# A change to a kernel

A Trainium2 kernel in raw Bass. Each change is traced through the code before it is run; then its result is given, and at the end why.

## The inputs

From the reference program:

~~~python
D_MODEL = 1024
BATCH = 1
SEQ = 512
DEPTH = 2
HEAD_DIM = 64
N_HEADS = D_MODEL // HEAD_DIM
N_MIXERS = 4
GROUP_HEADS = N_HEADS // N_MIXERS
GROUP_WIDTH = GROUP_HEADS * HEAD_DIM
D_FF = 4 * D_MODEL
NORM_EPS = 1e-6
Q_BLOCK = 128
NEG_INF = -1e30
FORCE = 1e30
TINY = 1e-30
N_BUCKETS = 32
MAX_DISTANCE = 128
N_BIAS_HEADS = 3 * GROUP_HEADS
MOBA_BLOCK = 256
MOBA_TOPK = 3
MOBA_Q_CHUNK = 64
NSA_KV_DIM = HEAD_DIM
CMP_LEN = 32
CMP_STRIDE = 16
CMP_HIDDEN = 256
SLC_LEN = 64
SLC_TOPN = 4
WINDOW = 512
DIFF_HALF = HEAD_DIM // 2
SPLIT_SIZES = ((GROUP_WIDTH,) * 3
               + (GROUP_WIDTH,) * 3
               + (GROUP_WIDTH,)
               + (NSA_KV_DIM,) * 6
               + (3 * GROUP_HEADS,)
               + (GROUP_WIDTH,) * 3)
D_IN = sum(SPLIT_SIZES)
D_FF_2 = 2816
D_POOL = 256
POOL_WINDOWS = (2, 4, 8, 16)
POOL_GROUP = D_POOL // len(POOL_WINDOWS)
D_CONV = 256
CONV_WIDTH = 3
NA_HEADS = 8
NA_HEAD_DIM = 64
D_NA = NA_HEADS * NA_HEAD_DIM
def setup_inputs(seed=0):
    out = dict(first_inputs(seed))
    for name, value in second_inputs(seed + 1).items():
        if name != "x":
            out[name + "_2"] = value
    return out
def setup_inputs(seed=0):
    import zlib
    import numpy as np
    out = dict(_drawn_inputs(seed))
    spreads = {}
    factors = {'cmp_pos_k': 23.094,
     'cmp_pos_v': 3.044,
     'diff_lambda': 15.2,
     'pool_scale_2': 3.249,
     'rpb_2': 64.0}
    for name, (base, spread) in spreads.items():
        noise = np.random.default_rng([zlib.crc32(name.encode()), seed]).standard_normal(out[name].shape)
        drawn = base * np.exp(spread * noise) if base else spread * noise
        out[name] = jnp.asarray(drawn.astype(out[name].dtype))
    for name, factor in factors.items():
        out[name] = (out[name] * factor).astype(out[name].dtype)
    return out
~~~

## The kernel

This version passes the check below. Parts that the changes do not touch are left out, as marked.

~~~python
import math
from collections import namedtuple
from contextlib import ExitStack
import numpy as np
import concourse.bass as bass
from concourse import mybir
ALU = mybir.AluOpType
ACT = mybir.ActivationFunctionType
AX = mybir.AxisListType
F32 = mybir.dt.float32
F32R = mybir.dt.float32r
P = 128
DEPTH = 2
SEQ = 512
D_MODEL = 1024
NT = SEQ // P
NC = D_MODEL // P
HEAD = 64
# ... lines 19 to 33 left out
DIFF_HALF = HEAD // 2
# ... lines 35 to 51 left out
PART = 8
# ... lines 53 to 55 left out
SLOTS = 4
BLOCKS_AT = 12 * SEQ
PIECE = NC * P
R_ATT, R_OUT = 8, NC // SLOTS
R_UP, R_DOWN = PART // SLOTS, NC // SLOTS
ROUND_OUT = R_ATT
ROUND_MLP = ROUND_OUT + R_OUT
# ... lines 63 to 65 left out
ROUNDS_FFN = sum(R_GU) + len(PARTS2) * R_DOWN
ROUND_NA = ROUNDS_FFN
NA_PIECES = 3 * NA_PAIRS + 8
ROUND_OUT2 = ROUND_NA + NA_PIECES // SLOTS
ROUND_FFN2 = ROUND_OUT2 + R_OUT
ROUNDS2 = ROUND_FFN2 + ROUNDS_FFN
ROUND_B2 = DEPTH * ROUNDS1
GP_SETUP = NC // 2
GP_MLP = 12 + NC
# ... lines 75 to 77 left out
GP_NA = GP_FFN
# ... lines 79 to 82 left out
SPLITS1, SPLITS2 = 1, 4
SPLIT_B2 = DEPTH * SPLITS1 + 1
# ... lines 85 to 99 left out
STATS = 8
# ... lines 101 to 103 left out
A_AT = {name: n for n, name in enumerate(A_ORDER)}
# ... lines 105 to 155 left out
    at, out = 0, {}
# ... lines 157 to 165 left out
def emit(nc, x_in, weights, const_in, bucket_in, par1_in, par2_in, table_in, rpb_in, out):
    with ExitStack() as ctx:
        def sb(name, shape, dtype=F32):
            return ctx.enter_context(nc.sbuf_tensor(name, shape, dtype))
        def sem(name):
            return ctx.enter_context(nc.semaphore(name))
        bias_rows = nc.dram_tensor("bias_rows", (12, SEQ + P), F32, kind="Internal").ap()
        bias_scratch = nc.dram_tensor("bias_scratch", (12, P, SEQ + P), F32, kind="Internal").ap()
        xT = sb("xT", [P, NC, SEQ])
# ... lines 175 to 177 left out
        opH = sb("opH", [P, NC, SEQ], F32R)
        opL = sb("opL", [P, NC, SEQ], F32R)
        wraw = sb("wraw", [P, SLOTS, PIECE])
        wH = sb("wH", [P, SLOTS, PIECE], F32R)
        wL = sb("wL", [P, SLOTS, PIECE], F32R)
# ... lines 183 to 188 left out
        with ExitStack() as blocks_ctx:
            blocks_ctx.enter_context(nc.sbuf_tensor("below_blocks", [P, BLOCKS_AT], F32))
            blk = blocks_ctx.enter_context(nc.sbuf_tensor("blk", [P, CMP_LEN, 2 * HEAD], F32R))
            blkH, blkL = blk[:, :, 0:HEAD], blk[:, :, HEAD:2 * HEAD]
        with ExitStack() as scaled_ctx:
            scaled_ctx.enter_context(nc.sbuf_tensor("below_scaled", [P, 16 * SEQ], F32))
            scaledL = scaled_ctx.enter_context(nc.sbuf_tensor("scaledL", [P, NC, SEQ], F32R))
        big = sb("big", [P, 32 * SEQ])
        rows = sb("rows", [P, 2, SEQ])
# ... lines 198 to 202 left out
        with ExitStack() as centre_ctx:
            centre = centre_ctx.enter_context(nc.sbuf_tensor("centre", [P, SEQ], F32R))
# ... lines 205 to 211 left out
        ident, ones = c("ident"), c("ones")
# ... lines 213 to 275 left out
        chunk_squares = space[:, 28:30, :]
        stat = rows[:, 1, :]
        square_sum, variance = space[:, 30, :], space[:, 31, :]
# ... lines 279 to 293 left out
        eps_norm, eps_ln, one_col = bit(1), bit(1), bit(1)
# ... lines 295 to 302 left out
        def bank(name):
            return ctx.enter_context(nc.psum_tensor(name, [P, SEQ], F32))
        acc = [bank("acc0"), bank("acc1")]
        scp = [bank("score0"), bank("score1")]
        trp = [bank("trans0"), bank("trans1")]
        outp, spare = bank("outp"), bank("spare")
        w_loaded = [sem(f"w_loaded{s}") for s in range(SLOTS)]
        pieces_done, half_streamed = sem("pieces_done"), sem("half_streamed")
        evacuated = [sem("evacuated0"), sem("evacuated1")]
# ... lines 312 to 315 left out
        split_done, high_done = sem("split_done"), sem("high_done")
        op_raw, op_hi, op_lo = sem("op_raw"), sem("op_hi"), sem("op_lo")
        plain_hi, plain_lo = sem("plain_hi"), sem("plain_lo")
        gate_scaled, block_sums, blocks_rounded = sem("gate_scaled"), sem("block_sums"), sem("blocks_rounded")
        plain_hi_read, plain_lo_read = sem("plain_hi_read"), sem("plain_lo_read")
        x_stat_ready = sem("x_stat_ready")
# ... lines 322 to 329 stand in the diff
        pe_end, act_end, dve_end, pool_end = sem("pe_end"), sem("act_end"), sem("dve_end"), sem("pool_end")
        x_turned, vec_ready, vec_copied, tab_set = (sem("x_turned"), sem("vec_ready"), sem("vec_copied"),
                                                            sem("tab_set"))
# ... lines 333 to 336 left out
        ln_summed, ln_squared, ln_var, ln_rstd, ln_scaled = (
            sem("ln_summed"), sem("ln_squared"), sem("ln_var"), sem("ln_rstd"), sem("ln_scaled"))
# ... lines 339 to 341 left out
        bias_loaded = [None if a is None else sem(f"bias_loaded{n}") for n, a in enumerate(stage_bias)]
# ... lines 343 to 365 left out
        def settle(eng, *waits):
            waits = [(s, eng.compute_val(value)) for s, value in waits]
            eng.wait_ge(const_loaded, 16)
            for s, value in waits:
                eng.wait_ge(s, value)
# ... lines 371 to 374 left out
        out_banks = [acc + trp, [spare, outp, scp[1], scp[0]]]
        def out_rows(half, t):
            return big[:, (2 * t + half) * SEQ:(2 * t + half + 1) * SEQ]
        def x_bank(t, half):
            return (acc, trp)[t % 2][half]
        def x_part(a, t, half):
# ... lines 381 to 386 stand in the diff
            return bank[:, :].rearrange("p (k s) -> p k s", k=SLOTS)
        @block.sync
        def _(sp):
            first = CONST["neg_rows"][1]
            sp.dma_start(const[:, 0:first], const_in[:, 0:first]).then_inc(const_loaded, 16)
            def piece(offset, width, slot, split):
                if split is not None:
                    sp.wait_ge(split_done, split)
                sp.dma_start(wraw[:, slot, 0:width], bass.AP(weights.tensor, offset, [[width, P], [1, width]])
                             ).then_inc(w_loaded[slot], 16)
            size = P * PIECE
            for t in range(NT):
                if t < SLOTS - 1:
                    piece(t * size, PIECE, t, None)
                sp.dma_start(big[:, t * D_MODEL:(t + 1) * D_MODEL], x_in[t * P:(t + 1) * P, :]).then_inc(x_loaded[t], 16)
# ... lines 402 to 435 left out
            for half, t, copied in [(0, t, (out_copied[0], t + 1)) for t in range(NT)] + [
# ... lines 437 to 439 left out
                cols = slice(half * SEQ, (half + 1) * SEQ)
# ... lines 441 to 443 left out
        def _(pe):
            def product(slot, rnd, accum, n=NC, hi=opH, lo=opL, ready=None):
                pe.wait_ge(split_done, rnd * SLOTS + slot + 1)
                for k in range(n):
                    if ready is not None:
                        pe.wait_ge(*ready(k))
                    w = slice(k * P, (k + 1) * P)
                    pe.matmul(accum[:, :], wH[:, slot, w], hi[:, k, :], start=k == 0, stop=False)
                    pe.matmul(accum[:, :], wH[:, slot, w], lo[:, k, :], start=False, stop=False)
                    mm = pe.matmul(accum[:, :], wL[:, slot, w], hi[:, k, :], start=False, stop=k == n - 1)
                mm.then_inc(pieces_done, 1)
# ... lines 455 to 464 left out
            def first_groups(n, rnd, gp, banks):
                for j in range(2):
                    pe.wait_ge(evacuated[j], gp)
                pe.wait_ge(split_done, rnd * SLOTS + len(banks))
                for k in range(NC):
                    pe.wait_ge(op_hi, n * NC + (k + 1))
                    w = slice(k * P, (k + 1) * P)
                    for j, bank in enumerate(banks):
                        pe.matmul(bank[:, :], wH[:, j, w], opH[:, k, :], start=k == 0, stop=False)
                        pe.matmul(bank[:, :], wL[:, j, w], opH[:, k, :], start=False, stop=False)
                for j, bank in enumerate(banks):
                    for k in range(NC):
                        pe.wait_ge(op_lo, n * NC + (k + 1))
                        mm = pe.matmul(bank[:, :], wH[:, j, k * P:(k + 1) * P], opL[:, k, :],
                                       start=False, stop=k == NC - 1)
                    mm.then_inc(pieces_done, 1)
            def plain_groups(layer, gp):
                rnd, banks, gate = layer * ROUNDS1, acc + trp, A_AT["g"]
# ... lines 483 to 485 left out
                for k in range(NC):
                    pe.wait_ge(plain_hi, layer * NC + (k + 1))
                    w = slice(k * P, (k + 1) * P)
                    for j in (2, 0, 1):
                        if k == 0:
                            pe.wait_ge(split_done, rnd * SLOTS + (j + 1))
                            if j < 2:
                                pe.wait_ge(evacuated[j], gp)
                        pe.matmul(banks[j][:, :], wH[:, j, w], opH[:, k, :], start=k == 0, stop=False)
                        pe.matmul(banks[j][:, :], wL[:, j, w], opH[:, k, :], start=False, stop=False)
                    if k == (SLOTS + 1 if layer == 0 else SLOTS):
                        pe.wait_ge(*((x_stat_ready, 1) if layer == 0 else (stat_ready, 2 * layer)))
                        pe.matmul(scp[0][:, :], ones, stat, start=True, stop=True).then_inc(summed, 1)
# ... lines 499 to 502 left out
                for j in range(gate + 1):
                    for k in range(NC):
                        pe.wait_ge(plain_lo, layer * NC + (k + 1))
                        mm = pe.matmul(banks[j][:, :], wH[:, j, k * P:(k + 1) * P], opL[:, k, :],
                                       start=False, stop=k == NC - 1)
                        if k == NC - 1:
# ... lines 509 to 514 stand in the diff
                pe.wait_ge(split_done, rnd * SLOTS + (slot + 1))
                for k in range(n):
                    w = slice(k * P, (k + 1) * P)
                    pe.matmul(accum, wH[:, slot, w], hi[:, k, :], start=k == 0, stop=False)
                    pe.matmul(accum, wH[:, slot, w], lo[:, k, :], start=False, stop=False)
                    pe.matmul(accum, wL[:, slot, w], hi[:, k, :], start=False, stop=False)
                    if d == 2 and k == n - 4:
                        pe.wait_ge(evacuated[0], gp + 1)
                        pe.matmul(scp[0][:, :], ones, xT[:, 0, :], start=True, stop=True).then_inc(centre_summed, 1)
                if d == 2:
                    pe.wait_ge(centre_ready, m + 1)
                    pe.matmul(scp[1][:, :], share[:, :], centre[:, :], start=True, stop=True
                              ).then_inc(centre_out, 1)
                pe.matmul(accum, share[:, :], centre[:, :], start=False, stop=True).then_inc(pieces_done, 1)
# ... lines 529 to 535 stand in the diff
                keep_warm(rnd, 3)
                pe.wait_ge(last_squared, last)
                pe.matmul(scp[0][:, :], ones, last_square, start=False, stop=True).then_inc(summed, 1)
                keep_warm(rnd, 13)
                finish(pe, pe_end)
# ... lines 541 to 551 stand in the diff
                    pass
            def half_of(a, hh):
                return a[HEAD * hh:HEAD * (hh + 1)]
            def q_tile(hh, t, q=qT):
# ... lines 556 to 562 left out
            def attention(layer):
                at = layer * MAPS1
                done, gp = layer * (ROUNDS1 * SLOTS), layer * GPS1 + GP_SETUP
                def open_piece(name):
                    m = A_BANK[name]
                    pe.wait_ge(evacuated[m % 2], gp + m // 2)
                    pe.wait_ge(split_done, done + (A_AT[name] + 1))
# ... lines 570 to 800 left out
            def neighbourhood(layer):
# ... lines 802 to 804 left out
                gp = layer * GPS2 + (GP_B2 + GP_NA)
# ... lines 806 to 857 left out
                for i in range(2):
                    settle(pe, (pooled, layer * 2 + i + 1))
                    for g in range(2):
                        mm = pe.matmul(half_of(scp[i], g)[:, :], half_of(p2("pool_w"), g)[:, i * HEAD:(i + 1) * HEAD],
                                       half_of(side[:, i, :], g), start=True, stop=True)
                    mm.then_inc(pool_mm, 1)
                finish(pe, pe_end)
# ... lines 865 to 872 stand in the diff
                        for d in range(NC):
                            if d < 2:
                                group(d, rounds + r_gu, gps + n, n, hidH, hidL,
                                      (lambda k: (hid_ready, hids + k + 1)) if d == 0 else None)
                            else:
                                centred_group(d, rounds + r_gu, gps + n, n, hidH, hidL, m)
                    else:
                        down(rounds + r_gu, gps + n, hids, n)
                    rounds, gps, hids = rounds + r_gu + R_DOWN, gps + n + NC // 2, hids + n
            def turn_x(t):
                pe.wait_ge(x_loaded[t], 16)
                for k in range(NC):
                    half = k // SLOTS
                    if t >= 2 and k % SLOTS == 0:
                        pe.wait_ge(evacuated[half], t - 1)
# ... lines 888 to 904 left out
            for layer in range(DEPTH):
                stage = layer * STAGES1 + 1
                attention(layer)
                rounds, gps = layer * ROUNDS1 + ROUND_MLP, layer * GPS1 + (GP_SETUP + GP_MLP)
# ... lines 909 to 916 left out
                with pe.Fori(1, PARTS1) as part:
                    rounds = layer * ROUNDS1 + part * R_PART1 + ROUND_MLP
                    gps = layer * GPS1 + part * GP_PART1 + (GP_SETUP + GP_MLP)
# ... lines 920 to 926 left out
            for layer in range(DEPTH):
                stage = layer * STAGES2 + ST_B2
                rounds, gps = layer * ROUNDS2 + ROUND_B2, layer * GPS2 + GP_B2
# ... lines 930 to 940 left out
            for k in range(NC):
                half = k // SLOTS
# ... lines 943 to 949 left out
        def _(act):
            def copy(to, src, scale=1.0):
                return act.activation(to, src, ACT.Copy, scale=scale)
            def power(rs, src, scale, eps, n_ready):
                act.activation(rs, src, ACT.Ln, scale=scale, bias=eps)
                act.drain()
                act.activation(rs, rs, ACT.Exp, scale=-0.5).then_inc(n_ready, 1)
            def op_high(src, k, n=None):
# ... lines 958 to 961 left out
                copy(opH[:, k, :], src[:, k, :]).then_inc(op_hi, 1)
            def norm(n):
                act.wait_ge(summed, n + 1)
                power(rows[:, 0, :], scp[0][:, :], 1.0 / D_MODEL, eps_norm, rstd_ready)
            def norm_high(at, to):
                for k in range(NC):
                    op_high(to, k, at)
            def centred_squares(m, gp, rounds):
                def next_high(d):
                    rnd, slot = rounds + d // SLOTS, d % SLOTS
                    act.wait_ge(w_loaded[slot], rnd * 16 + 32)
                    act.wait_ge(pieces_done, rnd * SLOTS + (slot + 1))
                    copy(wH[:, slot, :], wraw[:, slot, :]).then_inc(next_rounded, 1)
                next_high(0)
                next_high(1)
                act.wait_ge(centre_summed, m + 1)
# ... lines 978 to 1004 stand in the diff
                finish(act, act_end)
            def load_t5(to, head, heads, loaded):
                act.dma_start(to, bass.AP(bias_scratch.tensor, head * (P * (SEQ + P)) + (P - 1),
# ... lines 1008 to 1012 left out
            def attention(layer):
                at = layer * MAPS1
                done = layer * (ROUNDS1 * SLOTS)
                def high_for(n):
# ... lines 1017 to 1019 left out
                    copy(wH[:, slot, :], wraw[:, slot, :]).then_inc(high_done, 1)
                def out_of(name):
                    m = A_BANK[name]
                    act.wait_ge(pieces_done, done + (A_AT[name] + 1))
                    scale = 1.0
                    if name[0] == "v":
                        to = vT
                    elif name[0] in "qk":
                        core = int(name[1])
                        to = cores[core]["qk".index(name[0])]
                        if name[0] == "q":
                            scale = (DIFF_HALF if core in (2, 3) else HEAD) ** -0.5
                    elif name[0] == "p":
                        to, scale = side[:, 4 + int(name[1]), :], HEAD ** -0.5
# ... lines 1034 to 1060 left out
                act.activation(gates, outp[:, :].rearrange("p (t g) -> p t g", t=NT)[:, :, 0:12], ACT.Exp,
                               scale=-1.0).then_inc(gate_exp, 1)
# ... lines 1063 to 1081 left out
                act.activation(gt[:, :, 0:N_CMP], gt[:, :, 0:N_CMP], ACT.Exp,
                               scale=-2.0 * math.sqrt(2.0 / math.pi)).then_inc(hid_exp, 1)
# ... lines 1084 to 1193 left out
                gps = layer * GPS1 + (GP_SETUP + 12 + NC // 2)
# ... lines 1195 to 1205 left out
            def neighbourhood(layer):
                mb = layer * (2 * NA_UNITS) + DEPTH * MAPS1
                tb = layer * (2 * NA_UNITS) + DEPTH * TRS1
                def out_of(n):
# ... lines 1210 to 1212 left out
                    src, done = (outp if n == 2 else acc[n % 2])[:, :], evacuated[n % 2]
# ... lines 1214 to 1227 left out
                def exponential(u):
                    width = NA_KEYS[u % NT]
                    for hh in range(2):
# ... lines 1231 to 1234 left out
                        act.activation(prob[:, m % 4, 0:width], score[:, hh, 0:width], ACT.Exp,
                                       bias=negmax[:, m % STATS:m % STATS + 1], scale=-1.0,
# ... lines 1237 to 1261 left out
            def ffn(stage, rounds, count, m, at, which):
                def gate(r, j, src):
                    settle(act, (pieces_done, r * SLOTS + rounds * SLOTS + 2 * j + 1),
                           *[(evacuated[1], r * 2 + count)][j:])
                    act.activation(evac[:, j, :], src[:, :], ACT.Silu).then_inc(evacuated[0], 1)
                    act.drain().then_inc(silu_ready, 1)
                act.preload_act_table(ACT.Silu)
                for part, (r_gu, n) in enumerate(zip(R_GU, PARTS2)):
                    if part == 0:
                        for j, src in enumerate((acc[0], trp[0])):
                            gate(0, j, src)
                    with act.Fori(1 if part == 0 else 0, r_gu) as r:
                        for j in range(2):
                            gate(r, j, acc[0])
                    rounds, count = rounds + r_gu + R_DOWN, count + n + NC // 2
                act.preload_act_table_set("natural_log_exp_and_others")
                centred_squares(m, count - NC // 2, rounds - R_DOWN)
                layer_norm(m, at, which)
            def load_par1(layer):
                act.dma_start(par1[:, :], par1_in[bass.ds(layer, 1)].rearrange("o p n -> p (o n)")
                              ).then_inc(par_loaded, 16)
            def plain_high(k):
                act.activation(opH[:, k, :], xT[:, k, :], ACT.Copy, scale=p1("norm_attn")[:, k:k + 1]
                               ).then_inc(plain_hi, 1)
# ... lines 1286 to 1291 left out
            copy(tab33[N_BUCKETS:N_BUCKETS + 1, :], c("neg_rows")[N_BUCKETS:N_BUCKETS + 1, :]).then_inc(tab_set, 1)
            for t in range(NT):
                act.wait_ge(x_turned, 2 * t + 1)
                copy(x_part(xT, t, 0), by_chunk(x_bank(t, 0))).then_inc(evacuated[0], 1)
# ... lines 1296 to 1300 left out
                act.activation(x_part(squares, t, 0), x_part(xT, t, 0), ACT.Square).then_inc(squared, 1)
# ... lines 1302 to 1313 left out
            for layer in range(DEPTH):
# ... lines 1315 to 1322 left out
                with act.Fori(0, PARTS1) as part:
                    gps = layer * GPS1 + part * GP_PART1 + (GP_SETUP + GP_MLP)
# ... lines 1325 to 1332 left out
                else:
                    settle(act, (evacuated[1], layer * GPS1 + (GPS1 + GP_SETUP)))
                    act.activation(last_square, xT[:, NC - 1, :], ACT.Square).then_inc(last_squared, 1)
# ... lines 1336 to 1340 left out
            for layer in range(DEPTH):
# ... lines 1342 to 1351 left out
                neighbourhood(layer)
                begin(act, stage + ST_OUT2)
                for k in range(NC):
                    op_high(mixT, k)
                centred_squares(layer * 3 + 1, layer * GPS2 + (GP_B2 + GP_OUT2),
                                layer * ROUNDS2 + (ROUND_B2 + ROUND_OUT2))
                layer_norm(layer * 3 + 1, layer * SPLITS2 + (SPLIT_B2 + 2), 1)
                ffn(stage + ST_FFN2, layer * ROUNDS2 + (ROUND_B2 + ROUND_FFN2), layer * GPS2 + (GP_B2 + GP_FFN2),
                    layer * 3 + 2, layer * SPLITS2 + (SPLIT_B2 + 3), 2)
            for t in (2, 3):
                act.wait_ge(out_turned, NT + t + 1)
                copy(out_rows(1, t), out_banks[1][t][:, :]).then_inc(out_copied[2], 1)
        @block.vector
        def _(dve):
            def split(rnd, slot):
                dve.wait_ge(w_loaded[slot], rnd * 16 + 32)
                dve.wait_ge(pieces_done, rnd * SLOTS + slot + 1)
                split_piece(slot)
# ... lines 1370 to 1372 left out
            def low_part(slot):
                dve.drain()
                dve.tensor_tensor(wL[:, slot, :], wraw[:, slot, :], wH[:, slot, :].bitcast(F32), ALU.subtract
                                  ).then_inc(split_done, 1)
            def low_parts(src, n, first=0, last=NC):
                for k in range(first, last):
# ... lines 1379 to 1382 left out
                    dve.tensor_tensor(opL[:, k, :], src[:, k, :], opH[:, k, :].bitcast(F32), ALU.subtract
                                      ).then_inc(op_lo, 1)
# ... lines 1385 to 1389 left out
            def plain_low(n, k):
                dve.wait_ge(plain_hi, n * NC + (k + 1))
                dve.scalar_tensor_tensor(opL[:, k, :], xT[:, k, :], p1("norm_attn")[:, k:k + 1],
                                         opH[:, k, :].bitcast(F32), ALU.mult, ALU.subtract).then_inc(plain_lo, 1)
            def scaled_out(layer, name):
                n = A_AT[name]
                dve.wait_ge(pieces_done, layer * (ROUNDS1 * SLOTS) + (n + 1))
                dve.tensor_tensor(side[:, n, :], (acc + trp)[n][:, :], rows[:, 0, :], ALU.mult
                                  ).then_inc(evacuated[n % 2], 1)
            def add_out_plain(rounds, n):
                for j in range(NC):
                    add_tile(rounds, j // SLOTS, j % SLOTS, None)
                    if j > 0:
# ... lines 1403 to 1416 stand in the diff
                        dve.wait_ge(centre_out, m + 1)
# ... lines 1418 to 1458 stand in the diff
                            dve.wait_ge(out_turned, half * NT + t + 1)
                            dve.tensor_copy(out_rows(half, t), out_banks[half][t][:, :]).then_inc(out_copied[half], 1)
                    return
                for k in range(NC):
                    settle(dve, (op_hi, at * NC + k + 1))
                    dve.scalar_tensor_tensor(opL[:, k, :], xT[:, k, :], biases[k], opH[:, k, :].bitcast(F32),
                                             ALU.add, ALU.subtract).then_inc(op_lo, 1)
# ... lines 1466 to 1470 left out
            def attention(layer):
                at = layer * MAPS1
                gp = layer * GPS1 + GP_SETUP
# ... lines 1474 to 1744 left out
            def neighbourhood(layer):
                mb = layer * (2 * NA_UNITS) + DEPTH * MAPS1
                tb = layer * (2 * NA_UNITS) + DEPTH * TRS1
                gp = layer * GPS2 + (GP_B2 + GP_NA)
# ... lines 1749 to 1753 left out
                def add_bias(u):
# ... lines 1755 to 1757 left out
                    bias = (first_bias, inner_bias, last_bias)[part]
# ... lines 1759 to 1820 left out
            def add_tile(rounds, r, j, scale):
# ... lines 1822 to 1824 left out
                if scale is None:
                    ins = dve.tensor_tensor(x, acc[j % 2][:, :], x, ALU.add)
                else:
                    ins = dve.scalar_tensor_tensor(x, x, scale, acc[j % 2][:, :], ALU.mult, ALU.add)
# ... lines 1829 to 1841 left out
            def ffn(stage, rounds, silu, m, which, at, par_at=None):
                def hidden(r, j, src):
# ... lines 1844 to 1846 left out
                    dve.scalar_tensor_tensor(raw[:, j, :], src[:, :], 0.5, evac[:, j, :], ALU.mult,
                                             ALU.mult).then_inc(evacuated[1], 1)
# ... lines 1849 to 1854 left out
                for part, (r_gu, n) in enumerate(zip(R_GU, PARTS2)):
# ... lines 1856 to 1858 left out
                    with dve.Fori(1 if part == 0 else 0, r_gu) as r:
                        for j in range(2):
                            hidden(r, j, acc[1])
                    if part < len(PARTS2) - 1:
                        add_out(rounds + r_gu, ALPHA if part == 0 else None)
                    else:
                        add_centred(rounds + r_gu, m, None)
# ... lines 1866 to 1873 stand in the diff
            dve.memset(eps_ln, LN_EPS)
            dve.memset(one_col, 1.0)
            dve.memset(vc_diag[:, :], 0.0)
# ... lines 1877 to 1879 left out
            for t in range(NT):
                if t < SLOTS - 1:
                    dve.wait_ge(w_loaded[t], 16)
                    split_piece(t)
                dve.wait_ge(x_turned, 2 * t + 2)
                dve.tensor_copy(x_part(xT, t, 1), by_chunk(x_bank(t, 1))).then_inc(evacuated[1], 1)
            dve.wait_ge(w_loaded[SLOTS - 1], 16)
# ... lines 1887 to 1929 left out
            for layer in range(DEPTH):
                stage = layer * STAGES2 + ST_B2
                ffn(stage + ST_FFN1, layer * ROUNDS2 + ROUND_B2, layer * (2 * sum(PARTS2)),
                    layer * 3, 0, layer * SPLITS2 + SPLIT_B2, layer * 16 + 16 * (DEPTH + 2))
                begin(dve, stage + ST_NA)
                neighbourhood(layer)
                begin(dve, stage + ST_OUT2)
                low_parts(mixT, layer * SPLITS2 + (SPLIT_B2 + 1))
# ... lines 1938 to 1944 stand in the diff
        @block.gpsimd
        def _(pool):
            def add_squares(layer, gp):
                for k in range(NC if layer < DEPTH - 1 else NC - 1):
                    settle(pool, (evacuated[k % 2], gp + (k // 2 + 1)))
                    pool.drain()
                    to = stat if k == 0 else chunk_squares[:, k % 2, :]
# ... lines 1952 to 1966 left out
            def window_means(i):
# ... lines 1968 to 1976 left out
                at, done = 0, 0
# ... lines 1978 to 2003 left out
            for layer in range(DEPTH):
# ... lines 2005 to 2032 left out
                gps = layer * GPS1 + GP_SETUP
# ... lines 2034 to 2043 left out
            for layer in range(DEPTH):
                stage = layer * STAGES2 + ST_B2
                gps = layer * GPS2 + GP_B2
# ... lines 2047 to 2050 left out
                gp = layer * GPS2 + (GP_B2 + GP_NA)
# ... lines 2052 to 2117 left out
    at = np.concatenate([[0], np.cumsum(sizes)]).tolist()
# ... lines 2119 to 2124 left out
        both = np.concatenate([g[n][l].reshape(CMP_LEN, HEAD, CMP_HIDDEN).transpose(1, 0, 2)
                               for n in ("cmp_k_w1", "cmp_v_w1")], 0)
# ... lines 2127 to 2197 left out
        at = (RPB_PAD - 1 + (np.arange(NA_HEADS) * RPB_H * RPB_W)[None, :, None, None]
              + ((GRID_H - 1 - row)[:, None, None, None] + np.arange(GRID_H)[None, None, :, None]) * RPB_W
              - col[:, None, None, None] + np.arange(NA_REACH)[None, None, None, :])
# ... lines 2201 to 2229 left out
~~~

## The check

Each version is built for the chip and then run in the instruction-level simulator with its race detector on. The run must end, and the outputs must be finite and agree with the reference within bounds. A version can fail by a data race, a semaphore race, a deadlock, NaN or inf, wrong values, a read of memory that it has not written, or a refusal by the build. The simulator fills memory that was never written with NaN and refuses most reads of bytes that still belong to an earlier tile. The race detector takes semaphore waits and drains, with what follows from them, as order. Queue order serves between TensorE's matmuls and transposes, except in the row-tile case below; on another engine it does not order a compute instruction's write after an earlier compute instruction's read, whatever the distance. It also counts as data races, when nothing orders them, two engines on one PSUM bank and 32-partition quadrant, reads included; two matmuls from different row tiles of one tiling mode into one bank and quadrant; and two Pool instructions in which different Q7 cores both read or both write the same 16 partitions, the cores being counted from each operand's start partition. A wait on an engine's compute instruction covers its earlier compute instructions. Most reads of SBUF or PSUM bytes last written under another tensor's name are refused, padding included.

## Change 1, to the kernel above

~~~diff
--- before.py
+++ after.py
@@ -322,8 +322,8 @@
         last_squared, next_rounded = sem("last_squared"), sem("next_rounded")
         centre_summed, centre_ready, centre_out, first_centred = (
             sem("centre_summed"), sem("centre_ready"), sem("centre_out"), sem("first_centred"))
-        squares_added, ln_total, mean_squared, var_ready = (
-            sem("squares_added"), sem("ln_total"), sem("mean_squared"), sem("var_ready"))
+        squares_added, half_added, tail_squared, mean_squared, var_ready = (
+            sem("squares_added"), sem("half_added"), sem("tail_squared"), sem("mean_squared"), sem("var_ready"))
         hid_ready, relu_ready = sem("hid_ready"), sem("relu_ready")
         bias_stored = [sem(f"bias_stored{n}") for n in range(3)]
         rows_stored, t5_loaded, stored = sem("rows_stored"), sem("t5_loaded"), sem("stored")
@@ -381,6 +381,8 @@
             return a[:, half * SLOTS:(half + 1) * SLOTS, t * P:(t + 1) * P]
         diagonal = [(slice(HEAD * kv, HEAD * (kv + 1)), slice(CMP_PAD * kv, CMP_PAD * kv + N_CMP))
                     for kv in range(2)]
+        halves = (slice(0, SEQ // 2), slice(SEQ // 2, SEQ))
+        var_banks = (scp[1], spare)
         def by_key(bank, n):
             return bank[:, 0:n * P].rearrange("p (j s) -> p j s", s=P)
         def by_chunk(bank):
@@ -509,6 +511,28 @@
                             mm.then_inc(pieces_done, 1)
                         elif j == gate:
                             mm.then_inc(plain_lo_read, 1)
+            def four_groups(n, rnd, gp):
+                banks = acc + trp
+                for j in range(2):
+                    pe.wait_ge(evacuated[j], gp)
+                pe.wait_ge(split_done, rnd * SLOTS + (SLOTS - 1))
+                for k in range(NC):
+                    pe.wait_ge(op_hi, n * NC + (k + 1))
+                    w = slice(k * P, (k + 1) * P)
+                    for j in range(SLOTS - 1):
+                        pe.matmul(banks[j][:, :], wH[:, j, w], opH[:, k, :], start=k == 0, stop=False)
+                        pe.matmul(banks[j][:, :], wL[:, j, w], opH[:, k, :], start=False, stop=False)
+                pe.wait_ge(split_done, rnd * SLOTS + SLOTS)
+                for k in range(NC):
+                    w = slice(k * P, (k + 1) * P)
+                    pe.matmul(trp[1][:, :], wH[:, SLOTS - 1, w], opH[:, k, :], start=k == 0, stop=False)
+                    pe.matmul(trp[1][:, :], wL[:, SLOTS - 1, w], opH[:, k, :], start=False, stop=False)
+                for j, bank in enumerate(banks):
+                    for k in range(NC):
+                        pe.wait_ge(op_lo, n * NC + (k + 1))
+                        mm = pe.matmul(bank[:, :], wH[:, j, k * P:(k + 1) * P], opL[:, k, :],
+                                       start=False, stop=k == NC - 1)
+                    mm.then_inc(pieces_done, 1)
             def centred_group(d, rounds, gp, n, hi, lo, m):
                 rnd, slot, accum = rounds + d // SLOTS, d % SLOTS, acc[d % 2][:, :]
                 pe.wait_ge(evacuated[d % 2], gp + d // 2)
@@ -529,7 +553,7 @@
             def keep_warm(rnd, count):
                 pe.wait_ge(split_done, rnd * SLOTS + 1)
                 for _ in range(count):
-                    pe.matmul(spare[:, :], wH[:, 0, 0:P], wH[:, 0, 0:SEQ], start=True, stop=True)
+                    pe.matmul(outp[:, :], wH[:, 0, 0:P], wH[:, 0, 0:SEQ], start=True, stop=True)
             def norm(n, last, rnd):
                 settle(pe, (stat_ready, n))
                 pe.matmul(scp[0][:, :], ones, stat, start=True, stop=False)
@@ -541,11 +565,17 @@
             def layer_norm(m, rnd, gp):
                 settle(pe, (ln_stat_ready, m + 1))
                 pe.matmul(scp[0][:, :], ones, stat, start=True, stop=False)
-                settle(pe, (evacuated[1], gp + NC // 2))
-                pe.matmul(scp[0][:, :], ones, xT[:, NC - 1, :], start=False, stop=True).then_inc(ln_summed, 1)
-                settle(pe, (ln_total, m + 1))
-                pe.matmul(scp[1][:, :], ones, square_sum, start=True, stop=True).then_inc(ln_var, 1)
-                keep_warm(rnd, 13)
+                for half, added in zip(halves, ((half_added, m + 1), (evacuated[1], gp + NC // 2))):
+                    settle(pe, added)
+                    mm = pe.matmul(scp[0][:, half], ones, xT[:, NC - 1, half], start=False, stop=half is halves[1])
+                mm.then_inc(ln_summed, 1)
+                pe.wait_ge(squares_added, (m + 1) * (NC - 1))
+                for n, (half, bank) in enumerate(zip(halves, var_banks)):
+                    pe.matmul(bank[:, half], ones, square_sum[:, half], start=True, stop=False)
+                    pe.wait_ge(tail_squared, 2 * m + (n + 1))
+                    pe.matmul(bank[:, half], ones, chunk_squares[:, (NC - 1) % 2, half], start=False, stop=True
+                              ).then_inc(ln_var, 1)
+                keep_warm(rnd, 9)
                 finish(pe, pe_end)
             def rest_of(fill):
                 for _ in fill:
@@ -865,8 +895,7 @@
             def ffn(split, rounds, gps, hids, m):
                 for part, (r_gu, n) in enumerate(zip(R_GU, PARTS2)):
                     if part == 0:
-                        first_groups(split, rounds, gps, acc + trp[0:1])
-                        product(SLOTS - 1, rounds, trp[1])
+                        four_groups(split, rounds, gps)
                     with pe.Fori(1 if part == 0 else 0, r_gu) as r:
                         four(r + rounds, r * 2 + gps)
                     if part == len(PARTS2) - 1:
@@ -978,27 +1007,44 @@
                 copy(centre[:, :], scp[0][:, :], -1.0 / P).then_inc(centre_ready, 1)
                 next_high(2)
                 for k in range(NC):
-                    if 3 <= k < NC - 1:
+                    if 3 <= k < NC - 2:
                         next_high(k)
                     if k < 2:
                         act.wait_ge(first_centred, m + 1)
+                    elif k == NC - 1:
+                        act.wait_ge(squares_added, m * (NC - 1) + (k - 1))
+                        for half, added in zip(halves, ((half_added, m + 1), (evacuated[1], gp + NC // 2))):
+                            settle(act, added)
+                            act.activation(chunk_squares[:, k % 2, half], xT[:, k, half], ACT.Square
+                                           ).then_inc(tail_squared, 1)
+                        if m < 3 * DEPTH - 1:
+                            next_high(NC - 1)
+                        break
                     else:
                         settle(act, (evacuated[k % 2], gp + (k // 2 + 1)), (squares_added, m * (NC - 1) + (k - 1)))
                     act.activation(chunk_squares[:, k % 2, :], xT[:, k, :], ACT.Square).then_inc(ln_squared, 1)
+                    if k == NC - 2:
+                        next_high(k)
             def layer_norm(m, at, which):
                 act.wait_ge(ln_summed, m + 1)
-                act.activation(variance, scp[0][:, :], ACT.Square, scale=1.0 / D_MODEL).then_inc(mean_squared, 1)
-                act.wait_ge(var_ready, m + 1)
-                power(rows[:, 0, :], variance, 1.0, eps_ln, ln_rstd)
+                for half in halves:
+                    act.activation(variance[:, half], scp[0][:, half], ACT.Square, scale=1.0 / D_MODEL
+                                   ).then_inc(mean_squared, 1)
+                for n, half in enumerate(halves):
+                    act.wait_ge(var_ready, 2 * m + (n + 1))
+                    power(rows[:, 0, half], variance[:, half], 1.0, eps_ln, ln_rstd)
                 biases = [p2("ln_b")[:, which * NC + k:which * NC + k + 1] for k in range(NC)]
                 if m == 3 * DEPTH - 1:
                     for k in range(NC):
-                        act.wait_ge(ln_scaled, m * NC + k + 1)
+                        act.wait_ge(ln_scaled, m * (NC + 1) + (k + 2))
                         act.activation(xT[:, k, :], xT[:, k, :], ACT.Identity, bias=biases[k]).then_inc(out_ready, 1)
                     return
+                act.wait_ge(ln_scaled, m * (NC + 1) + 1)
+                act.activation(opH[:, 0, halves[0]], xT[:, 0, halves[0]], ACT.Identity, bias=biases[0])
                 for k in range(NC):
-                    act.wait_ge(ln_scaled, m * NC + k + 1)
-                    act.activation(opH[:, k, :], xT[:, k, :], ACT.Identity, bias=biases[k]).then_inc(op_hi, 1)
+                    act.wait_ge(ln_scaled, m * (NC + 1) + (k + 2))
+                    cols = halves[1] if k == 0 else slice(0, SEQ)
+                    act.activation(opH[:, k, cols], xT[:, k, cols], ACT.Identity, bias=biases[k]).then_inc(op_hi, 1)
                 for k in range(NC):
                     act.wait_ge(op_lo, at * NC + k + 1)
                     act.activation(xT[:, k, :], xT[:, k, :], ACT.Identity, bias=biases[k])
@@ -1403,14 +1449,27 @@
                         plain_low(n, j - 1)
                     split(rounds + j // SLOTS, j % SLOTS)
                 plain_low(n, NC - 1)
+            def next_low(m, d):
+                dve.wait_ge(next_rounded, m * NC + (d + 1))
+                dve.tensor_tensor(wL[:, d % SLOTS, :], wraw[:, d % SLOTS, :], wH[:, d % SLOTS, :].bitcast(F32),
+                                  ALU.subtract).then_inc(split_done, 1)
             def add_centred(rounds, m, scale):
-                def next_low(d):
-                    dve.wait_ge(next_rounded, m * (NC - 1) + (d + 1))
-                    dve.tensor_tensor(wL[:, d % SLOTS, :], wraw[:, d % SLOTS, :], wH[:, d % SLOTS, :].bitcast(F32),
-                                      ALU.subtract).then_inc(split_done, 1)
+                def add_last():
+                    dve.wait_ge(pieces_done, rounds * SLOTS + NC)
+                    for half, added in zip(halves, (half_added, evacuated[1])):
+                        x, out_sum = xT[:, NC - 1, half], acc[(NC - 1) % 2][:, half]
+                        if scale is None:
+                            ins = dve.tensor_tensor(x, out_sum, x, ALU.add)
+                        else:
+                            ins = dve.scalar_tensor_tensor(x, x, scale, out_sum, ALU.mult, ALU.add)
+                        ins.then_inc(added, 1)
                 for d in range(NC):
                     if d >= 3:
                         add_square(m, d - 1)
+                    if d == NC - 1:
+                        next_low(m, NC - 2)
+                        add_last()
+                        break
                     add_tile(rounds, d // SLOTS, d % SLOTS, scale)
                     if d == 2:
                         dve.drain()
@@ -1418,41 +1477,45 @@
                         for k in range(2):
                             ins = dve.tensor_tensor(xT[:, k, :], scp[1][:, :], xT[:, k, :], ALU.add)
                         ins.then_inc(first_centred, 1)
-                        next_low(2)
-                        dve.wait_ge(ln_squared, m * NC + 2)
+                        next_low(m, 2)
+                        dve.wait_ge(ln_squared, m * (NC - 1) + 2)
                         dve.tensor_tensor(square_sum, chunk_squares[:, 0, :], chunk_squares[:, 1, :], ALU.add
                                           ).then_inc(squares_added, 2)
                     if d < NC - 2 and d != 2:
-                        next_low(d)
-                add_square(m, NC - 1, ln_total)
-                next_low(NC - 2)
-            def add_square(m, k, done=None):
+                        next_low(m, d)
+            def add_square(m, k):
                 dve.drain()
-                dve.wait_ge(ln_squared, m * NC + (k + 1))
+                dve.wait_ge(ln_squared, m * (NC - 1) + (k + 1))
                 dve.tensor_tensor(square_sum, square_sum, chunk_squares[:, k % 2, :], ALU.add
-                                  ).then_inc(done or squares_added, 1)
+                                  ).then_inc(squares_added, 1)
             def layer_norm(m, which, at):
                 gains = [p2("ln_g")[:, which * NC + k:which * NC + k + 1] for k in range(NC)]
                 biases = [p2("ln_b")[:, which * NC + k:which * NC + k + 1] for k in range(NC)]
                 def centre(k):
                     dve.scalar_tensor_tensor(xT[:, k, :], scp[0][:, :], -1.0 / D_MODEL, xT[:, k, :], ALU.mult, ALU.add)
-                def scale(k):
-                    dve.scalar_tensor_tensor(xT[:, k, :], xT[:, k, :], gains[k], rows[:, 0, :], ALU.mult, ALU.mult
+                def scale(k, cols):
+                    dve.scalar_tensor_tensor(xT[:, k, cols], xT[:, k, cols], gains[k], rows[:, 0, cols], ALU.mult, ALU.mult
                                              ).then_inc(ln_scaled, 1)
-                dve.wait_ge(mean_squared, m + 1)
-                dve.wait_ge(ln_var, m + 1)
-                dve.scalar_tensor_tensor(variance, scp[1][:, :], 1.0 / D_MODEL, variance, ALU.mult, ALU.subtract
-                                         ).then_inc(var_ready, 1)
                 ahead = 3 if m == 3 * DEPTH - 1 else 2
+                dve.wait_ge(ln_summed, m + 1)
                 for k in range(ahead):
                     centre(k)
+                for n, (half, bank) in enumerate(zip(halves, var_banks)):
+                    dve.wait_ge(mean_squared, 2 * m + (n + 1))
+                    dve.wait_ge(ln_var, 2 * m + (n + 1))
+                    dve.scalar_tensor_tensor(variance[:, half], bank[:, half], 1.0 / D_MODEL, variance[:, half],
+                                             ALU.mult, ALU.subtract).then_inc(var_ready, 1)
                 dve.drain()
-                dve.wait_ge(ln_rstd, m + 1)
-                for k in range(NC):
-                    scale(k)
-                    if k + ahead < NC:
-                        centre(k + ahead)
+                for n, half in enumerate(halves):
+                    dve.wait_ge(ln_rstd, 2 * m + (n + 1))
+                    scale(0, half)
+                for k in range(1, NC):
+                    scale(k, slice(0, SEQ))
+                    if k + ahead - 1 < NC:
+                        centre(k + ahead - 1)
                         dve.drain()
+                if m < 3 * DEPTH - 1:
+                    next_low(m, NC - 1)
                 if m == 3 * DEPTH - 1:
                     for half in range(2):
                         for t in range(NT if half == 0 else 2):
@@ -1866,8 +1929,6 @@
                         if par_at is not None:
                             dve.wait_ge(par_loaded, par_at)
                         layer_norm(m, which, at)
-                        if m < 3 * DEPTH - 1:
-                            split(rounds + r_gu + 1, SLOTS - 1)
                     rounds, silu = rounds + r_gu + R_DOWN, silu + n
                 finish(dve, dve_end)
             dve.memset(eps_norm, NORM_EPS)
@@ -1938,7 +1999,6 @@
                 out_rounds = layer * ROUNDS2 + (ROUND_B2 + ROUND_OUT2)
                 add_centred(out_rounds, layer * 3 + 1, ALPHA)
                 layer_norm(layer * 3 + 1, 1, layer * SPLITS2 + (SPLIT_B2 + 2))
-                split(out_rounds + 1, SLOTS - 1)
                 finish(dve, dve_end)
                 ffn(stage + ST_FFN2, layer * ROUNDS2 + (ROUND_B2 + ROUND_FFN2),
                     layer * (2 * sum(PARTS2)) + sum(PARTS2), layer * 3 + 2, 2, layer * SPLITS2 + (SPLIT_B2 + 3))
~~~

### Trace

1. The diff, in order.
   - Semaphores: `ln_total` goes; `half_added` and `tail_squared` come.
   - Helpers: `halves` (columns 0:256 and 256:512) and `var_banks = (scp[1], spare)`.
   - PE `four_groups`: banks `acc + trp`, wH, wL, opH, opL, `split_done`, `op_hi`, `op_lo`, `pieces_done`.
   - `keep_warm` moves from `spare` to `outp`.
   - PE `layer_norm`: last xT chunk in halves into `scp[0]`; variance sums into `scp[1]` and `spare`; `ln_var` rises twice per m.
   - PE `ffn` calls `four_groups`.
   - ACT `centred_squares`: chunk 7 squared in halves, `next_high(7)` added. ACT `layer_norm`: halves of `variance` and `rows`, a split first `opH` chunk.
   - DVE `next_low`, `add_centred`, `add_square`, `layer_norm`: new counts, chunk 7 in halves, `centre` moved earlier.
   - Two `split(..., SLOTS - 1)` calls are removed.

2. `squares_added` count. DVE adds 2 at d = 2, then `add_square(m, d - 1)` for d = 3..7 handles k = 2..6, five more, so 7 per m. PE waits `(m + 1) * (NC - 1)` = 7 for m = 0, 14 for m = 1. ACT at k = 7 waits `m * 7 + 6`, which means that chunk 5's square, the previous user of `chunk_squares[:, 1]`, has been added. The counts agree.

3. `ln_squared`. ACT increments for k = 0..6 only, since k = 7 breaks out: 7 per m. DVE waits `m * 7 + 2` and `m * 7 + k + 1` up to k = 6. These match.

4. `next_rounded`. ACT calls `next_high` for 0, 1, 2, then 3, 4, 5 in the loop, 6 after the square of chunk 6, and 7 when m < 5: eight per m, seven for the last. DVE waits `m * NC + (d + 1)`, with d = 7 in `layer_norm` under the same condition. For m = 1, d = 0 the wait is 9, the first increment of that m. The removed `split` waited on `w_loaded` and `pieces_done`; `next_high(7)` has rnd = rounds + 1, slot 3 and the same two waits. Piece 6 is still split before piece 7, so `split_done` keeps its order.

5. Can `four_groups` stall? It waits `split_done` for three slots, then the fourth. `next_low(m, 7)` is issued by DVE before `low_parts`-like `op_lo` work, and needs only `next_high(7)`, issued before ACT's `layer_norm`. ACT's `op_hi` increments need `ln_scaled`, which comes before it on DVE. No cycle appears.

6. `add_last`. After `pieces_done` reaches `rounds * SLOTS + 8`, DVE updates columns 0:256 of xT chunk 7, raises `half_added`, then the rest raises `evacuated[1]`. PE waits `half_added >= m + 1`, multiplies half 0, then waits `evacuated[1]`. ACT waits on the same pair for its squares. DVE writes half 1 while others read half 0: disjoint SBUF bytes. PE writes `scp[0]` then, whereas DVE reads `acc[1]`, another bank. Closed.

7. PE group flags. `scp[0]` opens with `start=True` over 512 columns; both half matmuls use `start=False` and add. `half is halves[1]` is true for the second, as zip yields the same object. `var_banks` gives each half its own bank, so the second `start=True` does not clear the first half's written bits. DVE reading `scp[1][:, 0:256]` while PE fills `spare` touches different banks. `ln_var` is 2m + 1 when the first bank is finished. Sound.

8. `ln_scaled` count: two half scales of chunk 0, then seven, so 9 per m. ACT waits `m * 9 + 1` for the first half, then `m * 9 + k + 2`: k = 0 gives 2, k = 7 gives 9. Matches. `centre` order: with ahead = 2, chunks 0 and 1 first, chunk 2 at k = 1 followed by a drain, scaled at k = 2. For ahead = 3, chunk 3 is centred at k = 1. Last trip: k + 1 or k + 2 below 8 stops at chunk 7. Sound.

9. Who reads `scp[0]` after `ln_summed`? ACT: `act.wait_ge(ln_summed, m + 1)`, then two instructions `act.activation(variance[:, half], scp[0][:, half], ACT.Square, ...)`. DVE now: `dve.wait_ge(ln_summed, m + 1)`, then `centre(k)` for k = 0, 1, each reading `scp[0][:, :]` on all 128 partitions. Is anything between ACT's squares and these centres? DVE's wait `mean_squared, 2 * m + (n + 1)` stands after the centre loop. Formerly `dve.wait_ge(mean_squared, m + 1)` stood before it, and ACT's only read of the bank had then completed.

10. Test for m = 0. PE's second half matmul raises `ln_summed` to 1; both ACT and DVE are released by that one increment. ACT reads `scp[0]` columns 0:256 and 256:512, DVE reads columns 0:512 twice. Could ACT instead be ordered after the centres? ACT waits on nothing from DVE before its squares except `half_added` and `evacuated[1]`, both raised before PE finished the sum; its later `var_ready` wait comes after the squares. Could DVE be behind ACT through an earlier edge? DVE's last wait on ACT's compute before the centres is `next_rounded` for piece 6, or `ln_squared` for chunk 6, both earlier than ACT's mean squares; the `ln_summed` wait carries PE's past only, and PE never waited on those squares. Nothing orders the pair in either direction.

11. The pair is two engines reading one PSUM bank in the same quadrants. The Trainium skill's PSUM page says that ScalarE and VectorE on one bank and quadrant at once collide, reads against reads included. The check counts it as a data race. Reads of the same bytes do not excuse it.

12. Remaining: the `variance` halves are written by ACT, then rewritten by DVE after `mean_squared`, then read by ACT after `var_ready`; ordered. `rows[:, 0, half]` is read by DVE after `ln_rstd` 2m + 1 and 2m + 2. Other users of `outp` and `spare` near these stages are partly in lines left out.

13. Weighing: counts, group flags and buffer reuse hold. The fault is the early `centre`, unordered against ACT's mean squares on `scp[0]`; it is present on every schedule from the first layer norm, m = 0. No other printed line fails before it. The forecast is a PSUM bank conflict reported as a data race.

Verdict before the run: it fails with a data race (chance of passing: 4 in 100).

### Result

The version failed with a data race.

~~~text
PsumBankConflict: PSUM bank conflict (core 0): Activation READ(score0) and the earlier DVE READ(score0) both use PSUM bank 2, partitions 0-31, and nothing orders them: the earlier instruction is DVE instruction #1885 and engine Activation is only synchronized with DVE instructions through #1883.
Prior Instruction I-19776 : DVE TensorScalarPtr out=[dt.float32@xT_set+512:[[4096, 128], [1, 512]]] in=[dt.float32@score0_set:[[512, 128], [1, 512]], -0.0009765625, dt.float32@xT_set+512:[[4096, 128], [1, 512]]] op0=AluOpType.mult reverse0=False op1=AluOpType.add reverse1=False apply_transpose=False is_tensor_scalar_addr=False is_scalar_tensor_tensor=True is_tensor_tensor_scan=False negate_second_output=False 
Current Instruction I-14867 : ACT Activation wait:S[ln_summed]>=1 out=[dt.float32@big_set+15872:[[16384, 128], [1, 256]]] in=[dt.float32@score0_set:[[512, 128], [1, 256]], 0, 0.0009765625, 0] func=ActivationFunctionType.Square  update:S[mean_squared]++1
~~~

## Trying a fix

Step 9 found this, and step 10 tested it. The DVE TensorScalarPtr, instruction #1885 with -0.0009765625, is a `centre`; the Activation Square, 256 columns with `ln_summed` >= 1, is a `mean_squared` one. Activation is synchronized only through DVE #1883, and the shared bank is `score0`.

~~~diff
--- before.py
+++ after.py
@@ -1498,9 +1498,8 @@
                                              ).then_inc(ln_scaled, 1)
                 ahead = 3 if m == 3 * DEPTH - 1 else 2
-                dve.wait_ge(ln_summed, m + 1)
+                dve.wait_ge(mean_squared, 2 * m + 2)
                 for k in range(ahead):
                     centre(k)
                 for n, (half, bank) in enumerate(zip(halves, var_banks)):
-                    dve.wait_ge(mean_squared, 2 * m + (n + 1))
                     dve.wait_ge(ln_var, 2 * m + (n + 1))
                     dve.scalar_tensor_tensor(variance[:, half], bank[:, half], 1.0 / D_MODEL, variance[:, half],
~~~

Both mean squares now finish before the first `centre`, and PE's sum stays ordered through ACT's `ln_summed` wait. The count 2m + 2 matches two increments per m and covers the variance updates, so their own wait goes. ACT needs nothing from DVE in between, so no deadlock forms. The halves, two banks and early centring stay. The remaining risk is a hidden fault in left-out users of `outp` or `spare`. Chance of passing: 84 in 100.

The patched version failed with a data race.

~~~text
PsumBankConflict: PSUM bank conflict (core 0): PE WRITE(score0) and the earlier DVE READ(score0) both use PSUM bank 2, partitions 0-31, and nothing orders them: the earlier instruction is DVE instruction #3150 and engine PE is only synchronized with DVE instructions through #3149. Two engines may not access one 2048-byte PSUM bank within the same 32-partition quadrant at the same time, reads included and whether or not their bytes overlap (here partitions 0-127 on DVE and 0-127 on PE): the bank is one single-ported RAM per partition and the hardware does not arbitrate. On trn2 the NEFF runs to completion and NRT reports TRAINIUM_NC_ERROR_TYPE_PSUM_COLLISION (NRT_EXEC_COMPLETED_WITH_ERR, code 1004), a colliding read can return corrupted data and a colliding Activation or DVE write is mostly dropped; measured for every pairing of a PE write, an Activation read or write and a DVE read or write in one block, clean across quadrants and across banks. Order the two with a semaphore wait, or put them on different banks. (neuron-cc's scheduler fences such pairs, in a pass concourse does not r
~~~

### A second try, on top of the first

The first fault is gone: Activation no longer appears, and another race that it hid now shows. PE writes `score0` while DVE read #3150 is open; PE is ordered only through #3149. The likely place is the last norm, m = 5. `out_banks[1][3]` is `scp[0]`, and its turns, in left-out lines, likely follow `out_ready`, hence a `scale` of chunk 4 or later. With `ahead = 3` the old loop put `centre(7)` after `scale(4)`. The change's `centre(k + ahead - 1)` from k = 1 puts it after `scale(5)`, one trip later, so a wait that reaches `scale(5)` misses it. The repair must end the centres before half 1 can be turned, from chunk 4 on. `ahead = 5` puts chunk 7 after `scale(3)`; 4 would only restore the old place. Norms with m < 5 have `op_hi` up to `scale(7)`.

~~~diff
--- before.py
+++ after.py
@@ -1497,5 +1497,5 @@
                     dve.scalar_tensor_tensor(xT[:, k, cols], xT[:, k, cols], gains[k], rows[:, 0, cols], ALU.mult, ALU.mult
                                              ).then_inc(ln_scaled, 1)
-                ahead = 3 if m == 3 * DEPTH - 1 else 2
+                ahead = 5 if m == 3 * DEPTH - 1 else 2
                 dve.wait_ge(mean_squared, 2 * m + 2)
                 for k in range(ahead):
~~~

Chunks 0 to 4 are centred first, then 5, 6 and 7 at k = 1, 2 and 3, each drained before its scale. The scale of chunk 4 therefore follows every `scp[0]` read, and `out_ready` 5 carries that to PE. `ln_scaled` stays at nine per norm and no wait is added. The risk is that the message belongs to another norm or to a left-out writer, or that a further fault shows behind it. Chance of passing: 84 in 100.

The patched version passed the check.

The run confirms that the two moves together clear both reports; no chip ran it. The location of the second race at m = 5 stays a guess about left-out lines, and the second patch has no run without the first. The second try says that the centres must end before chunk 4 can be turned. That is more than the runs show: the kernel before the change passed with `centre(7)` after `scale(4)`, which `ahead = 4` would restore, and `ahead = 4` was not run. The patch cures the fault. Given up is the overlap of the centres with ACT's mean squares; the first variance half also waits for the second square and, in the last norm, for five centres instead of the change's three.

## Why change 1 failed

The deciding rule is the check's, one bank and quadrant for two unordered engines, and the Trainium skill's PSUM page agrees: a ScalarE read with a VectorE read raises the error, and colliding readers mostly get wrong data. Before the change, `dve.wait_ge(mean_squared, m + 1)` stood before `centre`, so ACT's read was over. A chip would be harmed whenever the reads overlap, which is likely here; not run.

The second race falls under the same rule, PE's write against a DVE read. A wait covers an engine's instructions only up to the one that it follows from. Before the change, `centre(k + ahead)` likely kept chunk 7's read ahead of the scale that PE's wait reached; PE's own lines are left out. `ahead = 5` puts all three later centres before `scale(4)`, so any wait on chunk 4 or a later one covers them.

The trace in hindsight. The forecast was right, and steps 9 to 11 decided it. Step 10 has one false sentence: "ACT waits on nothing from DVE before its squares except `half_added` and `evacuated[1]`". `centred_squares` also waits on `first_centred`, `squares_added` and `evacuated[k % 2]`. All are raised before `ln_summed`, so the conclusion stands. The recounts of steps 2, 3, 4 and 8 (7, 7, 8 and 9 per m) agree with the code.

The trace missed the second fault. Step 8 followed `ahead = 3` only for whether each chunk is centred before it is scaled, and did not ask which scale the last read of `scp[0]` now follows, although `out_banks` gives that bank to the output. Step 13's "buffer reuse hold" is therefore too wide: the second message shows that PE's reuse of `scp[0]` was not ordered after a DVE read of it. Step 12 left other users of `outp` and `spare` open; the patched version passed, so the check reports no fault in them.

To carry over. When a wait on one engine's completion is moved below a PSUM read, check whether that wait was what kept another engine's read of the same bank apart, since read against read also conflicts. When a loop is shifted by a trip, check also which later signal now covers its last read of the bank.
